# A decoder layer with two kinds of attention and routed experts

A Trainium2 kernel in raw Bass, and a series of changes to it. Each change is traced through the code, then its result is given.

The kernel runs one decoder layer over 512 tokens in four 128-row tiles, with one hand-written instruction stream per engine. The tensor engine projects eight head pairs, six with softmax attention and two with a stick-breaking form, then multiplies by the output weights in 24 `mix` steps that the vector engine adds into `x_rows` with a per-group root. The sums of squares behind those roots are built column by column in `PV`, PSUM bank 7, from entries of `squares` written by the scalar engine. Routing then picks two experts per token, an expert loop gathers rows and scatters results, and a last pass combines and normalises them. Counted semaphores alone order the engines, and many buffers are views of shared regions used again in later phases.

## The inputs

The reference program's inputs, by name, type and shape:

~~~text
x: float32 [1, 512, 1024]
ln1_g: float32 [1, 1024]
w_in: float32 [1, 1024, 3072]
mix_norm_g: float32 [1, 1024]
w_out: float32 [1, 1024, 1024]
ln2_g: float32 [1, 1024]
w_group_router: float32 [1, 1024, 4]
b_group_router: float32 [1, 4]
w_expert_router: float32 [1, 4, 1024, 4]
b_expert_router: float32 [1, 4, 4]
w_gate: float32 [1, 4, 4, 1024, 256]
w_up: float32 [1, 4, 4, 1024, 256]
w_down: float32 [1, 4, 4, 256, 1024]
final_norm_g: float32 [1024]
~~~

## The kernel

This version passes the check below. Parts that the changes do not touch are left out, as marked.

~~~python
import concourse.bass as bass
from concourse import mybir
from contextlib import ExitStack
P = 128
SEQ, D = 512, 1024
HEADS, HD = 16, 64
TILES = SEQ // P
KC = D // P
PAIRS = HEADS // 2
SOFT_PAIRS = 6
GROUPS, PER_GROUP = 4, 4
EXPERTS = GROUPS * PER_GROUP
DE = D // 4
RC = DE // P
ROUTES = GROUPS + EXPERTS
TOPK = 2
SLOT_TURNS = SEQ // P
EPS = 1e-6
NEG = -1e30
UNITS = 2 * TILES
SETS = 4
EXPERT_TURNS = EXPERTS // SETS
WORDS = KC * 2 * DE + RC * D
COLS = SLOT_TURNS * EXPERTS
BIG = 1 << 20
SLOPES = [2.0 ** (-8.0 * (i + 1) / 4) for i in range(4)] + [2.0 ** (-8.0 * (i + 1) / 8) for i in range(8)]
MIX_GROUPS = [(0, 2), (2, 6), (6, 8)]
MIX_STEPS = [(g, t, half) for g in range(3) for t in range(TILES) for half in range(2)]
MIX_BANKS = [5 + m % 2 if m < 4 * TILES else 3 + m % 4 for m in range(6 * TILES)]
FILLS = [0, 3, 8, 11, 12, 4 * TILES]
class Tally:
    def __init__(self, eng, sem):
        self.eng, self.sem, self.n, self.offset = eng, sem, 0, None
    def now(self):
        return self.n if self.offset is None else self.offset + self.n
    def mark(self, ins):
        ins.then_inc(self.sem, 1)
        self.n += 1
        return self.now()
    def wait(self, value=None):
        self.eng.wait_ge(self.sem, self.now() if value is None else value)
    def step(self, ins):
        self.mark(ins)
        self.wait()
    def enter(self, turn, per):
        self.first, self.per, self.offset = self.n, per, turn * per
    def leave(self, turns):
        assert self.n - self.first == self.per, (self.n - self.first, self.per)
        self.n, self.offset = self.first + turns * self.per, None
def decoder_layer(nc, x, gain1, w_qkv, gain_mix, w_out, gain2, w_route, b_route, w_expert, gain_final, out):
    F32, I32 = mybir.dt.float32, mybir.dt.int32
    U32, BF16 = mybir.dt.uint32, mybir.dt.bfloat16
    ALU, ACT = mybir.AluOpType, mybir.ActivationFunctionType
    ctx = ExitStack()
    with ctx:
        def sb(name, shape, dt=F32):
            return ctx.enter_context(nc.sbuf_tensor(name, shape, dt))
        def sem(name):
            return ctx.enter_context(nc.semaphore(name))
        x_rows = sb("x_rows", [P, TILES, D])
        gain_row = sb("gain_row", [P, D])
        set0 = sb("set0", [P, WORDS])
# ... lines 63 to 68 left out
        def part(region, words):
            at[0] += words
            return region[:, at[0] - words:at[0]]
# ... lines 72 to 79 left out
        SB_W = [SEQ - P * j for j in range(TILES)]
        SB_AT = [sum(SB_W[:j]) for j in range(TILES)]
        sb_n = sum(SB_W)
        vT = sb("vT", [P, SEQ])
        squares = [bias[:, 0, :], bias[:, 1, :], log_count[:, 0, :], log_count[:, 1, :], neg_dist, attn[:, sb_n:sb_n + SEQ]]
        soft = [wide[:, a * sb_n:(a + 1) * sb_n] for a in range(2)]
        stick = [wide[:, 2 * sb_n:3 * sb_n], attn[:, 0:sb_n]]
        h_rows = o_all[:, :, :].rearrange("p c t -> p (c t)").rearrange("p (t d) -> p t d", t=TILES)
        h2_rows = wide[:, :].rearrange("p (t d) -> p t d", t=TILES)
        ident, ones = sb("ident", [P, P]), sb("ones", [P, P])
        ones_b, before_b = sb("ones_b", [P, P], BF16), sb("before_b", [P, P], BF16)
        neg_tri, neg_ones, before = sb("neg_tri", [P, P]), sb("neg_ones", [P, P]), sb("before", [P, P])
        slope = sb("slope", [P, 2 * SOFT_PAIRS])
        dist_i = wide[:, 0:SEQ].bitcast(I32)
        mod_i = wide[:, SEQ:2 * SEQ].bitcast(I32)
        hits, count = wide[:, 2 * SEQ:3 * SEQ], wide[:, 3 * SEQ:4 * SEQ]
        gain_m = sb("gain_m", [P, PAIRS])
        mix_var, mix_root, mix_tmp = (sb(n, [P, 3 * TILES]) for n in ("mix_var", "mix_root", "mix_tmp"))
        wr = sb("wr", [P, KC, ROUTES])
        br = sb("br", [1, ROUTES])
# ... lines 100 to 102 left out
        logits = sb("logits", [P, TILES, ROUTES])
        pad = sb("pad", [P, 2 * TILES, 8])
        top = sb("top", [P, 2 * TILES, 8])
        top_i = sb("top_i", [P, 2 * TILES, 8], U32)
        idx_f = sb("idx_f", [P, 2 * TILES, 2])
        iota = sb("iota", [P, P])
        pick = sb("pick", [P, TILES, GROUPS])
        scr = sb("scr", [P, TILES, EXPERTS])
        chosen = sb("chosen", [P, TOPK, TILES, EXPERTS])
        member = sb("member", [P, TILES, EXPERTS], BF16)
        eid = sb("eid", [P, TOPK, TILES])
        rank = sb("rank", [P, TOPK, TILES])
        turn_f = sb("turn_f", [P, TOPK, TILES])
        tmp_f = sb("tmp_f", [P, TOPK, TILES])
        slot_f = sb("slot_f", [P, TOPK, TILES])
        token_f = sb("token_f", [P, TOPK, TILES])
        weight = sb("weight", [P, TOPK, TILES])
        gsm = sb("gsm", [P, 4, TILES])
        group_exp = sb("group_exp", [P, TILES, GROUPS])
# ... lines 122 to 128 left out
        with ExitStack() as projecting:
            def split(name, shape):
                return [projecting.enter_context(nc.sbuf_tensor(f"{name}_{part}", shape, mybir.dt.float32r))
                        for part in ("high", "low")]
            hT = split("hT", [P, KC, SEQ])
            w_even, w_odd = split("w_even", [P, KC, P]), split("w_odd", [P, KC, P])
            w_raw = projecting.enter_context(nc.sbuf_tensor("w_raw", [P, 2, KC, P], F32))
# ... lines 136 to 153 left out
        bank = [ctx.enter_context(nc.psum_tensor(f"bank{i}", [P, 512], F32)) for i in range(8)]
        S, T, O_BANK, PQ, PK, PV = bank[0:2], bank[2:4], bank[4], bank[5], bank[6], bank[7]
        h2_dram = nc.dram_tensor("h2_dram", [SEQ, D], F32).ap()
        y_dram = nc.dram_tensor("y_dram", [SEQ * TOPK, D], F32).ap()
# ... lines 158 to 188 left out
        def _(sp):
            for t in range(TILES):
                sp.dma_start(x_rows[:, t, :], x[t * P:(t + 1) * P, :]).then_inc(x_in[t], 16)
            sp.dma_start(gain_row[:, :], gain1.partition_broadcast(P)).then_inc(gain_in, 16)
            def load_w(n, w):
                sp.dma_start(w_whole[w], w_qkv[n, :, w * KC * P:(w + 1) * KC * P]
                             .rearrange("p (c m) -> p c m", c=KC)).then_inc(w_in[w], 16)
# ... lines 196 to 204 left out
            sp.wait_ge(rows_ready, TILES)
            sp.dma_start(gain_row[:, :], gain2.partition_broadcast(P)).then_inc(gain_in, 16)
            with sp.Fori(1, PAIRS) as n:
                sp.wait_ge(w_low[2], n)
# ... lines 209 to 214 left out
            sp.dma_start(sets[1], w_expert[1]).then_inc(expert_in[1], 16)
            sp.wait_ge(mixed, len(MIX_STEPS))
            sp.dma_start(sets[2], w_expert[2]).then_inc(expert_in[2], 16)
            sp.dma_start(sets[3], w_expert[3]).then_inc(expert_in[3], 16)
# ... lines 219 to 221 left out
            sp.wait_ge(h2_ready, TILES)
            sp.dma_start(gain_row[:, :], gain_final.partition_broadcast(P)).then_inc(gain_in, 16)
            sp.wait_ge(turns_ready, 1)
            turns = sp.value_load(turns_i[0:1, 0:1], min_val=EXPERT_TURNS, max_val=EXPERT_TURNS * SLOT_TURNS)
# ... lines 226 to 240 left out
        def _(pool):
            own = Tally(pool, pool_own)
            pool.memset(ident[:, :], 0.0).then_inc(pool_own, 1)
            pool.memset(neg_tri[:, :], -1.0).then_inc(pool_own, 1)
            pool.memset(before[:, :], 1.0).then_inc(pool_own, 1)
            own.n = 3
            own.wait()
# ... lines 248 to 255 left out
            own.wait()
            pool.memset(slot_to[:, COLS:], 2 * BIG).then_inc(consts_ready, 1)
            pool.iota(dist_i, pattern=[[-1, SEQ]], base=SEQ - P, channel_multiplier=1).then_inc(iota_ready, 1)
            pool.iota(neg_dist, pattern=[[1, SEQ]], base=P - SEQ, channel_multiplier=-1,
                      allow_small_or_imprecise_dtypes=True).then_inc(iota_ready, 1)
            pool.iota(iota[:, :], pattern=[[1, P]], base=0, channel_multiplier=0,
                      allow_small_or_imprecise_dtypes=True).then_inc(iota_ready, 1)
            pool.iota(token_f[:, :, :], pattern=[[1, TOPK], [TOPK * P, TILES]], base=1, channel_multiplier=TOPK,
                      allow_small_or_imprecise_dtypes=True).then_inc(iota_ready, 1)
            for h, s in enumerate(SLOPES):
                pool.memset(slope[:, h:h + 1], s).then_inc(iota_ready, 1)
            own.mark(pool.memset(log_count[:, 0, :], 0.0))
            own.wait()
            pool.wait_ge(log_ready, 1)
            for m in range(2):
                pool.affine_select(out=log_count[:, m, :], in_=log_count[:, m, :], compare_op=ALU.is_ge, fill=NEG,
                                   base=SEQ - P, pattern=[[-1, SEQ]], channel_multiplier=1).then_inc(log_ready, 1)
            pool.tensor_copy(ones_b[:, :], ones[:, :]).then_inc(consts_ready, 1)
            pool.tensor_copy(before_b[:, :], before[:, :]).then_inc(consts_ready, 1)
            pool.memset(pad[:, :, :], NEG).then_inc(consts_ready, 1)
            for g in range(2 * (PAIRS - SOFT_PAIRS)):
                for j in reversed(range(TILES)):
                    pool.wait_ge(stick_exp, g * TILES + TILES - j)
                    tile = stick[g % 2][:, SB_AT[j]:SB_AT[j] + P]
                    pool.affine_select(out=tile, in_=tile, compare_op=ALU.is_gt, fill=0.0,
                                       base=0, pattern=[[1, P]], channel_multiplier=-1).then_inc(stick_ready, 1)
            pool.wait_ge(h2_stored, 16 * TILES)
            pool.wait_ge(turns_ready, 1)
# ... lines 284 to 286 left out
            def gather(it, b):
                own.step(pool.tensor_copy(gather_at[:, b:b + 1], slot_of[:, bass.ds(it * SETS + b, 1)]))
                if not isinstance(it, int):
                    pool.tensor_tensor(pool_tick[:, b:b + 1], ones[0:1, 0:1], ones[0:1, 0:1], ALU.add)
                pool.indirect_dma_start(out=x_slot[:, b, :], out_offset=None, in_=h2_dram,
                                        in_offset=bass.IndirectOffsetOnAxis(ap=gather_at[:, b:b + 1].bitcast(U32), axis=0),
                                        bounds_check=last_token, oob_is_err=False).then_inc(gathered[b], 16)
            def scatter(it, b):
                pool.wait_ge(y0_copied, it * SETS + b + 1)
                pool.wait_ge(y1_copied, it * SETS + b + 1)
                own.step(pool.tensor_copy(scatter_at[:, b:b + 1], slot_to[:, bass.ds(it * SETS + b, 1)]))
                pool.tensor_tensor(pool_tick[:, SETS + b:SETS + b + 1], ones[0:1, 0:1], ones[0:1, 0:1], ALU.add)
                pool.indirect_dma_start(out=y_dram, out_offset=bass.IndirectOffsetOnAxis(ap=scatter_at[:, b:b + 1].bitcast(U32), axis=0),
                                        in_=y_slot[:, b, :], in_offset=None,
                                        bounds_check=last_row, oob_is_err=False).then_inc(scattered[b], 16)
# ... lines 302 to 310 left out
        def _(pe):
            pe.wait_ge(consts_ready, 1)
            pe.wait_ge(rows_ready, TILES)
            for c in range(KC):
# ... lines 315 to 319 left out
            def project(n, w, dst, done):
                pe.wait_ge(w_low[w], n + 1)
                terms = ((0, 0), (1, 0), (0, 1))
                for c in range(KC):
                    for k, (of_w, of_h) in enumerate(terms):
                        mm = pe.matmul(dst[:, :], w_split[w][of_w][:, c, :], hT[of_h][:, c, :],
                                       start=(c + k == 0), stop=(c == KC - 1 and k == 2))
                mm.then_inc(done, 1)
            def turn_v(n):
                pe.wait_ge(vT_ready, n + 1)
                for j in range(TILES):
                    mm = pe.transpose(PV[:, j * P:(j + 1) * P], vT[:, j * P:(j + 1) * P], ident[:, :])
                mm.then_inc(v_turned, 1)
# ... lines 333 to 335 left out
            def scores(n, u):
                a, i = divmod(u, TILES)
                w = (i + 1) * P
                if u >= 2:
                    pe.wait_ge(biased, n * UNITS + (u - 1))
                h = slice(a * HD, (a + 1) * HD)
                pe.matmul(S[u % 2][:, 0:w], qT[h, i * P:w], kT[h, 0:w], start=True, stop=True).then_inc(score_done, 1)
            def turn(n, u):
                a, i = divmod(u, TILES)
                pe.wait_ge(normed, n * UNITS + (u + 1))
                if u >= 2:
                    pe.wait_ge(probT_ready, n * UNITS + (u - 1))
                for j in range(i + 1):
                    mm = pe.transpose(T[u % 2][:, j * P:(j + 1) * P], prob[:, u % 4, j * P:(j + 1) * P], ident[:, :])
                mm.then_inc(prob_turned, 1)
# ... lines 351 to 378 left out
            Z = bank[0:4]
            def stick_z(n, a):
                g = 2 * (n - SOFT_PAIRS) + a
                h = slice(a * HD, (a + 1) * HD)
                for j in reversed(range(TILES)):
                    if g >= 1:
                        pe.wait_ge(stick_exp, (g - 1) * TILES + TILES - j)
                    pe.matmul(Z[j][:, 0:SB_W[j]], kT[h, j * P:(j + 1) * P], qT[h, j * P:SEQ], start=True, stop=False,
                              skip_group_check=True).then_inc(z_done, 1)
            def stick_tail(n, a):
                g = 2 * (n - SOFT_PAIRS) + a
                for j in reversed(range(TILES)):
                    pe.wait_ge(soft_ready, g * TILES + TILES - j)
                    for jj in reversed(range(j, TILES)):
                        mm = pe.matmul(Z[j][:, (jj - j) * P:SB_W[j]], (neg_tri if jj == j else neg_ones)[:, :],
                                       soft[a][:, SB_AT[jj]:SB_AT[jj] + SB_W[jj]], start=False, stop=(jj == j),
                                       skip_group_check=True)
                    mm.then_inc(stick_sum, 1)
            def sum_squares(lo, hi):
                for n in range(lo, hi):
                    g = [n < high for _, high in MIX_GROUPS].index(True)
                    pe.wait_ge(sq_ready, n + 1)
                    for t in range(TILES):
                        mm = pe.matmul(PV[:, g * TILES + t:g * TILES + t + 1], squares[n % len(squares)][:, t * P:(t + 1) * P], ones[:, 0:1],
                                       start=(n == lo and t == 0), stop=(n + 1 == hi), skip_group_check=True)
                    mm.then_inc(sq_summed, 1)
            def mix(first, end):
                for m in range(first, end):
                    g, t, half = MIX_STEPS[m]
                    bank_users = [i for i in range(m) if MIX_BANKS[i] == MIX_BANKS[m]]
                    if bank_users:
                        pe.wait_ge(x1_ready, bank_users[-1] + 1)
                    elif MIX_BANKS[m] == 4:
                        pe.wait_ge(o_ready, PAIRS + 1)
                    lo, hi = MIX_GROUPS[g]
                    if t + half == 0:
                        pe.wait_ge(wo_scaled, hi)
                        pe.wait_ge(o_ready, hi + 1)
                    for n in range(lo, hi):
                        mm = pe.matmul(bank[MIX_BANKS[m]][:, :], o_all[:, n, t * P:(t + 1) * P], wo[:, n, half * 512:(half + 1) * 512],
                                       start=(n == lo), stop=(n == hi - 1))
                    mm.then_inc(mixed, 1)
            def stick_values(n, a):
                values(n, a, lambda j: stick[a][:, SB_AT[j]:SB_AT[j] + SB_W[j]],
                       lambda: pe.wait_ge(stick_ready, (2 * (n - SOFT_PAIRS) + a + 1) * TILES))
# ... lines 424 to 445 left out
            stick_z(n, 1)
            mix(FILLS[1], FILLS[2])
            stick_values(n, 0)
            stick_tail(n, 1)
            mix(FILLS[2], FILLS[3])
            stick_values(n, 1)
            mix(FILLS[3], FILLS[4])
            pe.wait_ge(v_ready, PAIRS)
            sum_squares(SOFT_PAIRS, PAIRS)
            mix(FILLS[4], FILLS[5])
            def turn_h2(t):
                pe.wait_ge(h2_ready, t + 1)
                for c in range(KC):
                    if c % 4 == 0 and t:
                        pe.wait_ge(h2T_ready, 2 * t - 1 + c // 4)
                    mm = pe.transpose(S[c // 4][:, (c % 4) * P:(c % 4 + 1) * P], h2_rows[:, t, c * P:(c + 1) * P], ident[:, :])
                    if c % 4 == 3:
                        mm.then_inc(turned2, 1)
            def route(t):
                o = bank[2][:, t * ROUTES:(t + 1) * ROUTES]
                pe.matmul(o, ones[0:1, :], br[:, :], start=True, stop=False)
                for c in range(KC):
                    if c % 4 == 0:
                        pe.wait_ge(h2T_ready, 2 * t + 1 + c // 4)
                    mm = pe.matmul(o, h2T[:, t % 2, c, :], wr[:, c, :], start=False, stop=(c == KC - 1))
                mm.then_inc(routed, 1)
            pe.wait_ge(small_in, 48)
            first = FILLS[-1]
            mix(first, first + 4)
            for t in range(TILES):
                if t + 2 < TILES:
                    mix(first + 2 * t + 4, first + 2 * t + 6)
                turn_h2(t)
                route(t)
            pe.wait_ge(member_ready, 1)
            for t in range(TILES):
                for s in range(t + 1):
                    mm = pe.matmul(bank[3][:, t * EXPERTS:(t + 1) * EXPERTS], (before_b if s == t else ones_b)[:, :], member[:, s, :],
                                   start=(s == 0), stop=(s == t))
            mm.then_inc(ranked, 1)
            for t in range(TILES):
                mm = pe.matmul(bank[4][0:1, 0:EXPERTS], ones_b[:, 0:1], member[:, t, :], start=(t == 0), stop=(t == TILES - 1))
            mm.then_inc(counted, 1)
            pe.wait_ge(hot_ready, 1)
            for k in range(TOPK):
                for t in range(TILES):
                    mm = pe.matmul(bank[5][:, 0:COLS], slot_hot[:, k, t, :], place_hot[:, k, t, :],
                                   start=(k == 0 and t == 0), stop=(k == TOPK - 1 and t == TILES - 1))
            mm.then_inc(slots_done, 1)
            XT, GU, AT, Y = bank[0:2], bank[2:4], bank[4], bank[5:7]
            def turn_rows(it, b):
                pe.wait_ge(gathered[b], it * 16 + 16)
                for c in range(KC):
                    if c % 4 == 0 and not (isinstance(it, int) and it + b == 0):
                        pe.wait_ge(xT_ready, it * (2 * SETS) + 2 * b - 1 + c // 4)
                    mm = pe.transpose(XT[c // 4][:, (c % 4) * P:(c % 4 + 1) * P], x_slot[:, b, c * P:(c + 1) * P], ident[:, :])
                mm.then_inc(xT_done, 1)
# ... lines 503 to 513 left out
            def turn_act(it, b):
                pe.wait_ge(act_ready, it * SETS + b + 1)
                for c in range(RC):
                    mm = pe.transpose(AT[:, c * P:(c + 1) * P], act_t[:, 3, c * P:(c + 1) * P], ident[:, :])
                mm.then_inc(actT_done, 1)
            def down(it, b):
                w = sets[b][:, KC * 2 * DE:].rearrange("p (c d) -> p c d", c=RC)
                pe.wait_ge(actT_ready, it * SETS + b + 1)
                for half in range(2):
# ... lines 523 to 527 left out
                    mm.then_inc(y_done, 1)
            def expert_step(it, b, first=False):
                before = (it, b - 1) if b else (it - 1, SETS - 1)
                gate_up(it, b, 0)
                if not first:
                    turn_act(*before)
                gate_up(it, b, 1)
                turn_rows(*((it, b + 1) if b + 1 < SETS else (it + 1, 0)))
                if not first:
                    down(*before)
# ... lines 538 to 549 left out
        def _(act):
            own = Tally(act, act_own)
            act.preload_act_table_set("natural_log_exp_and_others")
            def root(v, r, wait, done):
                wait()
                own.step(act.activation(r, v, ACT.Ln))
                act.activation(r, r, ACT.Exp, scale=-0.5).then_inc(done, 1)
            for t in range(TILES):
                act.wait_ge(x_in[t], 16)
                act.activation(h_rows[:, t, :], x_rows[:, t, :], ACT.Square, accum_out=ss[:, t:t + 1]).then_inc(squares_done, 1)
            root(var[:, :], rs[:, :], lambda: act.wait_ge(root_in, 1), root_ready)
            def split_high(n, w):
                act.wait_ge(w_in[w], n * 16 + 16)
                if w == 2:
                    act.wait_ge(q_done, n + 1)
                elif not isinstance(n, int) or n:
                    act.wait_ge((v_done, k_done)[w], n)
                act.activation(w_split[w][0][:, :, :], w_whole[w], ACT.Copy).then_inc(w_high[w], 1)
# ... lines 568 to 574 left out
            def evac_q(n):
                act.wait_ge(q_done, n + 1)
                act.activation(qT, PQ[:, :], ACT.Copy, scale=HD ** -0.5).then_inc(qk_ready, 1)
            def evac_k(n):
                act.wait_ge(k_done, n + 1)
                act.activation(kT, PK[:, :], ACT.Copy).then_inc(qk_ready, 1)
# ... lines 581 to 583 left out
            def scale_wo(n):
                if isinstance(n, int):
                    rows = wo[:, n, :]
                else:
                    rows = wo[:, bass.ds(n, 1), :].rearrange("p a d -> p (a d)")
                act.activation(rows, rows, ACT.Copy, scale=gain_m[:, bass.ds(n, 1)]).then_inc(wo_scaled, 1)
            def exponent(n, u):
                a, i = divmod(u, TILES)
                w = (i + 1) * P
                act.wait_ge(biased, n * UNITS + (u + 1))
                act.activation(prob[:, u % 4, 0:w], prob[:, u % 4, 0:w], ACT.Exp, bias=neg_max[:, u:u + 1], scale=-1.0,
                               accum_out=den[:, u:u + 1]).then_inc(exp_done, 1)
            def store_T(n, u):
                a, i = divmod(u, TILES)
                act.wait_ge(prob_turned, n * UNITS + (u + 1))
                act.activation(probT[:, a, 0:i + 1, i * P:(i + 1) * P],
                               T[u % 2][:, 0:(i + 1) * P].rearrange("p (j q) -> p j q", q=P), ACT.Copy).then_inc(probT_ready, 1)
# ... lines 601 to 609 left out
                        act.wait_ge(small_in, 48)
                        scale_wo(n)
                evac_q(n + 1)
                split_high(n + 1, 2)
                store_T(n, UNITS - 2)
                evac_k(n + 1)
                store_T(n, UNITS - 1)
            def square(n):
                act.wait_ge(o_ready, n + 2)
                if n >= len(squares):
                    act.wait_ge(sq_summed, n + 1 - len(squares))
                act.activation(squares[n % len(squares)], o_all[:, n, :], ACT.Square).then_inc(sq_ready, 1)
            for n in range(SOFT_PAIRS, PAIRS):
                for a in range(2):
                    g = 2 * (n - SOFT_PAIRS) + a
                    for j in reversed(range(TILES)):
                        cols = stick[a][:, SB_AT[j]:SB_AT[j] + SB_W[j]]
                        act.wait_ge(z_done, g * TILES + TILES - j)
                        if g >= 2:
                            act.wait_ge(pv_done, 2 * SOFT_PAIRS + g - 1)
                        own.step(act.activation(cols, bank[j][:, 0:SB_W[j]], ACT.Abs))
                        own.step(act.activation(cols, cols, ACT.Exp, scale=-1.0))
                        act.activation(cols, cols, ACT.Ln, bias=1.0).then_inc(ln_done, 1)
                    for j in reversed(range(TILES)):
                        cols = stick[a][:, SB_AT[j]:SB_AT[j] + SB_W[j]]
                        act.wait_ge(stick_sum, g * TILES + TILES - j)
                        act.activation(cols, bank[j][:, 0:SB_W[j]], ACT.Exp).then_inc(stick_exp, 1)
                    if a == 0 and n == SOFT_PAIRS:
                        split_high(n + 1, 0)
# ... lines 639 to 652 left out
            def evac_h2T(t):
                for half in range(2):
                    act.wait_ge(turned2, 2 * t + half + 1)
                    act.activation(h2T[:, t % 2, 4 * half:4 * half + 4, :],
                                   bank[half][:, :].rearrange("p (c s) -> p c s", c=4), ACT.Copy).then_inc(h2T_ready, 1)
            for t in range(TILES):
                act.wait_ge(x1_ready, FILLS[-1] + 2 * t + 2)
                act.activation(h2_rows[:, t, :], x_rows[:, t, :], ACT.Square, accum_out=ss[:, t:t + 1]).then_inc(squares_done, 1)
                root(var[:, t:t + 1], rs[:, t:t + 1], lambda: act.wait_ge(root_in, 5 + t), root_ready)
                if t:
# ... lines 663 to 673 left out
            def evac_xT(it, b):
                act.wait_ge(xT_done, it * SETS + b + 1)
                for half in range(2):
                    act.activation(xT[:, b % 2, 4 * half:4 * half + 4, :],
                                   bank[half][:, :].rearrange("p (c s) -> p c s", c=4), ACT.Copy).then_inc(xT_ready, 1)
            def silu_exp(it, b):
                act.wait_ge(gu_done, it * SETS + b + 1)
                if not (isinstance(it, int) and it * SETS + b == 0):
                    act.wait_ge(act_ready, it * SETS + b)
                act.activation(act_t[:, 0, :], bank[2 + b % 2][:, 0:DE], ACT.Exp, scale=-1.0).then_inc(sig_ready, 1)
            def evac_actT(it, b):
                act.wait_ge(actT_done, it * SETS + b + 1)
                act.activation(actT[:, b % 2, :, :], bank[4][:, 0:DE].rearrange("p (c s) -> p c s", c=RC),
                               ACT.Copy).then_inc(actT_ready, 1)
            def evac_y0(it, b):
                act.wait_ge(y_done, it * (2 * SETS) + 2 * b + 1)
                if not isinstance(it, int):
                    act.wait_ge(scattered[b], it * 16)
                act.activation(y_slot[:, b, 0:512], bank[5][:, :], ACT.Copy).then_inc(y0_copied, 1)
            def expert_step(it, b, first=False):
                before = (it, b - 1) if b else (it - 1, SETS - 1)
                if not first:
                    evac_actT(*before)
                silu_exp(it, b)
                evac_xT(*((it, b + 1) if b + 1 < SETS else (it + 1, 0)))
                if not first:
                    evac_y0(*before)
# ... lines 701 to 709 left out
            for t in range(TILES):
                act.wait_ge(x2_ready, TOPK * (t + 1))
                act.activation(h2_rows[:, t, :], x_rows[:, t, :], ACT.Square, accum_out=ss[:, t:t + 1]).then_inc(sq2_done, 1)
                root(var[:, t:t + 1], rs[:, t:t + 1], lambda: act.wait_ge(root_in, 9 + t), root_ready)
        @block.vector
        def _(dve):
            own = Tally(dve, dve_own)
            roots = [0]
            def variance(v, total, n):
                dve.tensor_scalar(v, total, 1.0 / n, EPS, ALU.mult, ALU.add).then_inc(root_in, 1)
            def refine(v, r, tmp):
                roots[0] += 1
                dve.wait_ge(root_ready, roots[0])
                own.step(dve.tensor_tensor(tmp, r, r, ALU.mult))
                own.step(dve.tensor_tensor(tmp, tmp, v, ALU.mult))
                own.step(dve.tensor_scalar(tmp, tmp, -0.5, 1.5, ALU.mult, ALU.add))
                own.step(dve.tensor_tensor(r, r, tmp, ALU.mult))
# ... lines 727 to 729 left out
            refine(var[:, :], rs[:, :], nt[:, :])
            dve.wait_ge(gain_in, 16)
            for t in range(TILES):
                dve.scalar_tensor_tensor(out=h_rows[:, t, :], in0=x_rows[:, t, :], scalar=rs[:, t:t + 1], in1=gain_row[:, :],
                                         op0=ALU.mult, op1=ALU.mult).then_inc(rows_ready, 1)
            def split_low(n, w):
                high, low = w_split[w]
                dve.wait_ge(w_high[w], n + 1)
                dve.tensor_tensor(low[:, :, :], w_whole[w], high[:, :, :].bitcast(F32), ALU.subtract).then_inc(w_low[w], 1)
            split_low(0, 0)
            split_low(0, 1)
            for c in range(KC):
                dve.wait_ge(hT_high, c + 1)
                dve.tensor_tensor(hT[1][:, c, :], S[c % 2][:, :], hT[0][:, c, :].bitcast(F32), ALU.subtract).then_inc(hT_ready, 1)
            dve.wait_ge(iota_ready, 4 + len(SLOPES))
            own.step(dve.tensor_scalar(count, neg_dist, float(-P), None, ALU.is_ge))
            for dilation in (4, 16):
# ... lines 747 to 750 left out
            dve.wait_ge(count_ready, 2)
            dve.tensor_tensor(log_count[:, 1, :], log_count[:, 1, :], hits, ALU.add).then_inc(log_ready, 1)
            split_low(0, 2)
            dve.wait_ge(log_ready, 3)
            dve.sem_inc(o_ready, 1)
            def evac_vT(n):
                dve.wait_ge(v_done, n + 1)
                dve.tensor_copy(vT[:, :], PV[:, :]).then_inc(vT_ready, 1)
            def evac_v(n):
                dve.wait_ge(v_turned, n + 1)
                dve.tensor_copy(v_tok[:, :, :], PV[:, :].rearrange("p (j d) -> p j d", j=TILES)).then_inc(v_ready, 1)
            def bias_scores(n, u):
                a, i = divmod(u, TILES)
# ... lines 764 to 769 left out
            def normalise(n, u):
                a, i = divmod(u, TILES)
                w = (i + 1) * P
                dve.wait_ge(exp_done, n * UNITS + (u + 1))
                own.step(dve.reciprocal(rden[:, u:u + 1], den[:, u:u + 1]))
                dve.tensor_scalar(prob[:, u % 4, 0:w], prob[:, u % 4, 0:w], rden[:, u:u + 1], None, ALU.mult).then_inc(normed, 1)
            def evac_o(n):
                dve.wait_ge(pv_done, 2 * n + 2)
                if isinstance(n, int):
                    dst = o_all[:, n, :]
                else:
                    dst = o_all[:, bass.ds(n, 1), :].rearrange("p a t -> p (a t)")
                dve.tensor_copy(dst, O_BANK[:, :]).then_inc(o_ready, 1)
# ... lines 783 to 803 left out
            own.leave(SOFT_PAIRS)
            def add_mixed(first, end):
                for m in range(first, end):
                    g, t, half = MIX_STEPS[m]
                    cols = x_rows[:, t, half * 512:(half + 1) * 512]
                    dve.wait_ge(mixed, m + 1)
                    if m >= 2 * TILES:
                        dve.wait_ge(x1_ready, m + 1 - 2 * TILES)
                    dve.scalar_tensor_tensor(out=cols, in0=bank[MIX_BANKS[m]][:, :], scalar=mix_root[:, g * TILES + t:g * TILES + t + 1],
                                             in1=cols, op0=ALU.mult, op1=ALU.add).then_inc(x1_ready, 1)
            for n in range(SOFT_PAIRS, PAIRS):
                for a in range(2):
                    g = 2 * (n - SOFT_PAIRS) + a
                    for j in reversed(range(TILES)):
# ... lines 818 to 821 left out
                        diag = soft[a][:, SB_AT[j]:SB_AT[j] + P]
                        dve.tensor_tensor(diag, diag, before[:, :], ALU.mult).then_inc(soft_ready, 1)
                    if a == 0:
                        evac_vT(n)
# ... lines 826 to 832 left out
                if n == SOFT_PAIRS:
                    split_low(n + 1, 2)
                    dve.wait_ge(sq_summed, SOFT_PAIRS)
                    for g, (lo, hi) in enumerate(MIX_GROUPS[0:2]):
                        cols = slice(g * TILES, (g + 1) * TILES)
                        variance(mix_var[:, cols], PV[:, cols], (hi - lo) * P)
                    dve.wait_ge(root_in, 3)
                    refine(mix_var[:, 0:2 * TILES], mix_root[:, 0:2 * TILES], mix_tmp[:, 0:2 * TILES])
                    evac_o(n)
            add_mixed(FILLS[1], FILLS[3])
            evac_o(PAIRS - 1)
            add_mixed(FILLS[3], FILLS[4] + 1)
            dve.wait_ge(sq_summed, PAIRS)
            cols = slice(2 * TILES, 3 * TILES)
            variance(mix_var[:, cols], PV[:, cols], (PAIRS - SOFT_PAIRS) * P)
            dve.wait_ge(root_in, 4)
            refine(mix_var[:, cols], mix_root[:, cols], mix_tmp[:, cols])
            add_mixed(FILLS[4] + 1, FILLS[5])
            for t in range(TILES):
                add_mixed(FILLS[-1] + 2 * t, FILLS[-1] + 2 * t + 2)
                dve.wait_ge(squares_done, TILES + t + 1)
                variance(var[:, t:t + 1], ss[:, t:t + 1], D)
                dve.wait_ge(root_in, 5 + t)
                refine(var[:, t:t + 1], rs[:, t:t + 1], nt[:, t:t + 1])
                dve.wait_ge(gain_in, 32)
                dve.scalar_tensor_tensor(out=h2_rows[:, t, :], in0=x_rows[:, t, :], scalar=rs[:, t:t + 1], in1=gain_row[:, :],
                                         op0=ALU.mult, op1=ALU.mult).then_inc(h2_ready, 1)
            def best(lo):
                for t in range(lo, lo + TILES):
                    own.mark(dve.max(out=top[:, t, :], in_=pad[:, t, :]))
                own.wait()
                for t in range(lo, lo + TILES):
                    own.mark(dve.max_index(out=top_i[:, t, :], in_max=top[:, t, :], in_values=pad[:, t, :]))
                own.wait()
                own.step(dve.tensor_copy(idx_f[:, lo:lo + TILES, :], top_i[:, lo:lo + TILES, 0:2]))
            dve.wait_ge(routed, TILES)
            dve.wait_ge(consts_ready, 4)
            own.mark(dve.tensor_copy(logits[:, :, :], bank[2][:, 0:TILES * ROUTES].rearrange("p (t n) -> p t n", t=TILES)))
            own.step(dve.tensor_copy(pad[:, 0:TILES, 0:GROUPS],
                                     bank[2][:, 0:TILES * ROUTES].rearrange("p (t n) -> p t n", t=TILES)[:, :, 0:GROUPS]))
            best(0)
            dve.tensor_scalar(gsm[:, 0, :], top[:, 0:TILES, 0], -1.0, None, ALU.mult).then_inc(gate_in, 1)
            own.step(dve.tensor_tensor(pick[:, :, :], iota[:, 0:GROUPS].unsqueeze(1).to_broadcast([P, TILES, GROUPS]),
                                       idx_f[:, 0:TILES, 0:1].to_broadcast([P, TILES, GROUPS]), ALU.is_equal))
            for t in range(TILES):
                own.mark(dve.tensor_tensor(scr[:, t, :].rearrange("p (g e) -> p g e", g=GROUPS),
# ... lines 879 to 894 left out
            own.wait()
            dve.tensor_tensor(member[:, :, :], chosen[:, 0, :, :], chosen[:, 1, :, :], ALU.add).then_inc(member_ready, 1)
            dve.wait_ge(gate_out, TILES + 1)
            own.step(dve.tensor_scalar(gsm[:, 1, :], gsm[:, 2, :], 1.0, None, ALU.add))
# ... lines 899 to 935 left out
            def swiglu(it, b):
                gu = bank[2 + b % 2]
                dve.wait_ge(sig_ready, it * SETS + b + 1)
                own.step(dve.tensor_scalar(act_t[:, 1, :], act_t[:, 0, :], 1.0, None, ALU.add))
                own.step(dve.reciprocal(act_t[:, 1, :], act_t[:, 1, :]))
                own.step(dve.tensor_tensor(act_t[:, 2, :], gu[:, 0:DE], act_t[:, 1, :], ALU.mult))
                dve.tensor_tensor(act_t[:, 3, :], gu[:, DE:2 * DE], act_t[:, 2, :], ALU.mult).then_inc(act_ready, 1)
            def evac_y1(it, b):
                dve.wait_ge(y_done, it * (2 * SETS) + 2 * b + 2)
                if not isinstance(it, int):
                    dve.wait_ge(scattered[b], it * 16)
                dve.tensor_copy(y_slot[:, b, 512:1024], bank[6][:, :]).then_inc(y1_copied, 1)
            def expert_step(it, b, first=False):
                swiglu(it, b)
                if not first:
                    evac_y1(*((it, b - 1) if b else (it - 1, SETS - 1)))
            for b in range(SETS):
                expert_step(0, b, first=(b == 0))
            with dve.Fori(1, turns) as it:
                own.enter(it - 1, 3 * SETS)
                for b in range(SETS):
                    expert_step(it, b)
            evac_y1(last, SETS - 1)
            own = Tally(dve, end_own)
            def combine(t):
                dve.wait_ge(y_in[t], 16)
                for k in range(TOPK):
                    dve.scalar_tensor_tensor(out=x_rows[:, t, :], in0=y_pairs[t][:, k * D:(k + 1) * D],
                                             scalar=weight[:, k, t:t + 1], in1=x_rows[:, t, :], op0=ALU.mult,
                                             op1=ALU.add).then_inc(x2_ready, 1)
                    dve.wait_ge(x2_ready, TOPK * t + k + 1)
            def finish(t):
                dve.wait_ge(sq2_done, t + 1)
                variance(var[:, t:t + 1], ss[:, t:t + 1], D)
                dve.wait_ge(root_in, 9 + t)
                refine(var[:, t:t + 1], rs[:, t:t + 1], nt[:, t:t + 1])
                dve.scalar_tensor_tensor(out=h2_rows[:, t, :], in0=x_rows[:, t, :], scalar=rs[:, t:t + 1], in1=gain_row[:, :],
                                         op0=ALU.mult, op1=ALU.mult).then_inc(out_ready, 1)
            dve.wait_ge(gain_in, 48)
            for t in range(TILES):
                combine(t)
                if t:
                    finish(t - 1)
            finish(TILES - 1)
def kernel(x, ln1_g, w_in, mix_norm_g, w_out, ln2_g, w_group_router, b_group_router, w_expert_router,
           b_expert_router, w_gate, w_up, w_down, final_norm_g):
    import numpy as np
    import concourse.bacc as bacc
    from concourse.bass_utils import run_bass_kernel_spmd
    heads = [*range(0, 4), *range(8, 16), *range(4, 8)]
    cont = np.ascontiguousarray
    wi = np.asarray(w_in)[0].reshape(KC, P, 3, HEADS, HD)[:, :, :, heads].reshape(KC, P, 3, PAIRS, P)
    gate, up = (np.asarray(w)[0].reshape(EXPERTS, KC, P, DE) for w in (w_gate, w_up))
    gu = np.concatenate([gate, up], axis=-1).transpose(0, 2, 1, 3).reshape(EXPERTS, P, KC * 2 * DE)
    down = np.asarray(w_down)[0].reshape(EXPERTS, RC, P, D).transpose(0, 2, 1, 3).reshape(EXPERTS, P, RC * D)
    route = np.concatenate([np.asarray(w_group_router)[0],
                            np.asarray(w_expert_router)[0].transpose(1, 0, 2).reshape(D, EXPERTS)], axis=-1)
    arrays = {
        "x": cont(np.asarray(x)[0]),
        "gain1": cont(np.asarray(ln1_g)[0]),
        "w_qkv": cont(wi.transpose(3, 1, 2, 0, 4).reshape(PAIRS, P, 3 * KC * P)),
        "gain_mix": cont(np.asarray(mix_norm_g)[0].reshape(HEADS, HD)[heads].reshape(PAIRS, P).T),
        "w_out": cont(np.asarray(w_out)[0].reshape(HEADS, HD, D)[heads].reshape(PAIRS, P, D).transpose(1, 0, 2).reshape(P, PAIRS * D)),
        "gain2": cont(np.asarray(ln2_g)[0]),
        "w_route": cont(route.reshape(KC, P, ROUTES).transpose(1, 0, 2).reshape(P, KC * ROUTES)),
        "b_route": cont(np.concatenate([np.asarray(b_group_router)[0], np.asarray(b_expert_router)[0].reshape(EXPERTS)])[None]),
        "w_expert": cont(np.concatenate([gu, down], axis=-1)),
        "gain_final": cont(np.asarray(final_norm_g)),
    }
    nc = bacc.Bacc("TRN2", target_bir_lowering=False, num_devices=1)
    args = [nc.dram_tensor(n, a.shape, mybir.dt.float32, kind="ExternalInput").ap() for n, a in arrays.items()]
    out = nc.dram_tensor("out", (SEQ, D), mybir.dt.float32, kind="ExternalOutput").ap()
    decoder_layer(nc, *args, out)
    r = run_bass_kernel_spmd(nc, [arrays], core_ids=[0])
    return r.results[0]["out"].reshape(1, SEQ, D)
~~~

## The check

Each version is built for the chip and then run in the instruction-level simulator with its race detector on. The run must end, and the outputs must be finite and agree with the reference within bounds. A version can fail by a data race (a PSUM bank conflict among them), a semaphore race, a deadlock, NaN or inf, wrong values, a read of memory that it has not written, or a refusal by the build. The simulator fills memory that was never written with NaN and refuses most reads of bytes that still belong to an earlier tile.

## Change 1, to the kernel above

~~~diff
--- before.py
+++ after.py
@@ -866,7 +866,7 @@
                 own.wait()
                 own.step(dve.tensor_copy(idx_f[:, lo:lo + TILES, :], top_i[:, lo:lo + TILES, 0:2]))
             dve.wait_ge(routed, TILES)
-            dve.wait_ge(consts_ready, 4)
+            dve.wait_ge(consts_ready, 2)
             own.mark(dve.tensor_copy(logits[:, :, :], bank[2][:, 0:TILES * ROUTES].rearrange("p (t n) -> p t n", t=TILES)))
             own.step(dve.tensor_copy(pad[:, 0:TILES, 0:GROUPS],
                                      bank[2][:, 0:TILES * ROUTES].rearrange("p (t n) -> p t n", t=TILES)[:, :, 0:GROUPS]))
@@ -956,27 +956,24 @@
                 for b in range(SETS):
                     expert_step(it, b)
             evac_y1(last, SETS - 1)
-            own = Tally(dve, end_own)
-            def combine(t):
+            for t in range(TILES):
                 dve.wait_ge(y_in[t], 16)
                 for k in range(TOPK):
-                    dve.scalar_tensor_tensor(out=x_rows[:, t, :], in0=y_pairs[t][:, k * D:(k + 1) * D],
-                                             scalar=weight[:, k, t:t + 1], in1=x_rows[:, t, :], op0=ALU.mult,
-                                             op1=ALU.add).then_inc(x2_ready, 1)
+                    ins = dve.scalar_tensor_tensor(out=x_rows[:, t, :], in0=y_pairs[t][:, k * D:(k + 1) * D],
+                                                   scalar=weight[:, k, t:t + 1], in1=x_rows[:, t, :], op0=ALU.mult, op1=ALU.add)
+                    ins.then_inc(x2_ready, 1)
                     dve.wait_ge(x2_ready, TOPK * t + k + 1)
-            def finish(t):
+            for t in range(TILES):
                 dve.wait_ge(sq2_done, t + 1)
                 variance(var[:, t:t + 1], ss[:, t:t + 1], D)
+            end = Tally(dve, end_own)
+            own = end
+            dve.wait_ge(gain_in, 48)
+            for t in range(TILES):
                 dve.wait_ge(root_in, 9 + t)
                 refine(var[:, t:t + 1], rs[:, t:t + 1], nt[:, t:t + 1])
                 dve.scalar_tensor_tensor(out=h2_rows[:, t, :], in0=x_rows[:, t, :], scalar=rs[:, t:t + 1], in1=gain_row[:, :],
                                          op0=ALU.mult, op1=ALU.mult).then_inc(out_ready, 1)
-            dve.wait_ge(gain_in, 48)
-            for t in range(TILES):
-                combine(t)
-                if t:
-                    finish(t - 1)
-            finish(TILES - 1)
 def kernel(x, ln1_g, w_in, mix_norm_g, w_out, ln2_g, w_group_router, b_group_router, w_expert_router,
            b_expert_router, w_gate, w_up, w_down, final_norm_g):
     import numpy as np
~~~

The change lowers the vector engine's wait on `consts_ready` from 4 to 2 before routing and splits the final per-tile pipeline into separate passes for combining, variance and normalising. Two things are to be checked: whether the `pool` writes of `pad` and `before_b` are ordered before their first use, and whether each final `refine` follows its own tile's `root_in` and `root_ready` increments.

`pool` raises `consts_ready` with the memset of `slot_to`, the copies of `ones_b` and `before_b`, and the memset of `pad`, so a count of 2 stands before the last two. All four precede its loop of `affine_select` calls, which raise `stick_ready`. `stick_values` carries the tensor engine's wait for at least 4 of those, ahead of `route` and the ranking matmuls. By the Trainium skill's "GPSIMD Engine Reference", a core takes the next instruction after its share of the last, and completion needs all eight cores. A counted `affine_select` therefore proves `pad` and `before_b` written, and `dve.wait_ge(routed, TILES)` carries this to the vector engine.

Earlier `variance` calls bring `root_in` to 8, and the new pass makes it 9 to 12 in tile order, each after `sq2_done` at `t + 1`. The scalar engine's `root` for tile `t` waits for `9 + t`. Seven `refine` calls came before, so tile `t` waits for `root_ready` at `8 + t`. No combine or `variance` waits for a final `refine`, so no circle forms.

Verdict: it passes the check.

Result: the version passed the check.

## Change 2, on top of change 1

~~~diff
--- before.py
+++ after.py
@@ -27,7 +27,7 @@
 MIX_GROUPS = [(0, 2), (2, 6), (6, 8)]
 MIX_STEPS = [(g, t, half) for g in range(3) for t in range(TILES) for half in range(2)]
 MIX_BANKS = [5 + m % 2 if m < 4 * TILES else 3 + m % 4 for m in range(6 * TILES)]
-FILLS = [0, 3, 8, 11, 12, 4 * TILES]
+FILLS = [0, 3, 8, 11, 4 * TILES]
 class Tally:
     def __init__(self, eng, sem):
         self.eng, self.sem, self.n, self.offset = eng, sem, 0, None
@@ -49,7 +49,7 @@
         self.n, self.offset = self.first + turns * self.per, None
 def decoder_layer(nc, x, gain1, w_qkv, gain_mix, w_out, gain2, w_route, b_route, w_expert, gain_final, out):
     F32, I32 = mybir.dt.float32, mybir.dt.int32
-    U32, BF16 = mybir.dt.uint32, mybir.dt.bfloat16
+    U32 = mybir.dt.uint32
     ALU, ACT = mybir.AluOpType, mybir.ActivationFunctionType
     ctx = ExitStack()
     with ctx:
@@ -87,7 +87,6 @@
         h_rows = o_all[:, :, :].rearrange("p c t -> p (c t)").rearrange("p (t d) -> p t d", t=TILES)
         h2_rows = wide[:, :].rearrange("p (t d) -> p t d", t=TILES)
         ident, ones = sb("ident", [P, P]), sb("ones", [P, P])
-        ones_b, before_b = sb("ones_b", [P, P], BF16), sb("before_b", [P, P], BF16)
         neg_tri, neg_ones, before = sb("neg_tri", [P, P]), sb("neg_ones", [P, P]), sb("before", [P, P])
         slope = sb("slope", [P, 2 * SOFT_PAIRS])
         dist_i = wide[:, 0:SEQ].bitcast(I32)
@@ -109,7 +108,7 @@
         pick = sb("pick", [P, TILES, GROUPS])
         scr = sb("scr", [P, TILES, EXPERTS])
         chosen = sb("chosen", [P, TOPK, TILES, EXPERTS])
-        member = sb("member", [P, TILES, EXPERTS], BF16)
+        member = sb("member", [P, TILES, EXPERTS])
         eid = sb("eid", [P, TOPK, TILES])
         rank = sb("rank", [P, TOPK, TILES])
         turn_f = sb("turn_f", [P, TOPK, TILES])
@@ -270,8 +269,6 @@
             for m in range(2):
                 pool.affine_select(out=log_count[:, m, :], in_=log_count[:, m, :], compare_op=ALU.is_ge, fill=NEG,
                                    base=SEQ - P, pattern=[[-1, SEQ]], channel_multiplier=1).then_inc(log_ready, 1)
-            pool.tensor_copy(ones_b[:, :], ones[:, :]).then_inc(consts_ready, 1)
-            pool.tensor_copy(before_b[:, :], before[:, :]).then_inc(consts_ready, 1)
             pool.memset(pad[:, :, :], NEG).then_inc(consts_ready, 1)
             for g in range(2 * (PAIRS - SOFT_PAIRS)):
                 for j in reversed(range(TILES)):
@@ -400,7 +397,7 @@
                     pe.wait_ge(sq_ready, n + 1)
                     for t in range(TILES):
                         mm = pe.matmul(PV[:, g * TILES + t:g * TILES + t + 1], squares[n % len(squares)][:, t * P:(t + 1) * P], ones[:, 0:1],
-                                       start=(n == lo and t == 0), stop=(n + 1 == hi), skip_group_check=True)
+                                       start=(n == MIX_GROUPS[g][0]), stop=(n + 1 == MIX_GROUPS[g][1]), skip_group_check=True)
                     mm.then_inc(sq_summed, 1)
             def mix(first, end):
                 for m in range(first, end):
@@ -452,7 +449,6 @@
             mix(FILLS[3], FILLS[4])
             pe.wait_ge(v_ready, PAIRS)
             sum_squares(SOFT_PAIRS, PAIRS)
-            mix(FILLS[4], FILLS[5])
             def turn_h2(t):
                 pe.wait_ge(h2_ready, t + 1)
                 for c in range(KC):
@@ -471,20 +467,21 @@
                 mm.then_inc(routed, 1)
             pe.wait_ge(small_in, 48)
             first = FILLS[-1]
-            mix(first, first + 4)
-            for t in range(TILES):
-                if t + 2 < TILES:
-                    mix(first + 2 * t + 4, first + 2 * t + 6)
-                turn_h2(t)
-                route(t)
+            for t in range(TILES):
+                mix(first + 2 * t, first + 2 * t + 2)
+                if t:
+                    turn_h2(t - 1)
+                    route(t - 1)
+            turn_h2(TILES - 1)
+            route(TILES - 1)
             pe.wait_ge(member_ready, 1)
             for t in range(TILES):
                 for s in range(t + 1):
-                    mm = pe.matmul(bank[3][:, t * EXPERTS:(t + 1) * EXPERTS], (before_b if s == t else ones_b)[:, :], member[:, s, :],
+                    mm = pe.matmul(bank[3][:, t * EXPERTS:(t + 1) * EXPERTS], (before if s == t else ones)[:, :], member[:, s, :],
                                    start=(s == 0), stop=(s == t))
             mm.then_inc(ranked, 1)
             for t in range(TILES):
-                mm = pe.matmul(bank[4][0:1, 0:EXPERTS], ones_b[:, 0:1], member[:, t, :], start=(t == 0), stop=(t == TILES - 1))
+                mm = pe.matmul(bank[4][0:1, 0:EXPERTS], ones[:, 0:1], member[:, t, :], start=(t == 0), stop=(t == TILES - 1))
             mm.then_inc(counted, 1)
             pe.wait_ge(hot_ready, 1)
             for k in range(TOPK):
@@ -841,13 +838,12 @@
                     evac_o(n)
             add_mixed(FILLS[1], FILLS[3])
             evac_o(PAIRS - 1)
-            add_mixed(FILLS[3], FILLS[4] + 1)
+            add_mixed(FILLS[3], FILLS[4])
             dve.wait_ge(sq_summed, PAIRS)
             cols = slice(2 * TILES, 3 * TILES)
             variance(mix_var[:, cols], PV[:, cols], (PAIRS - SOFT_PAIRS) * P)
             dve.wait_ge(root_in, 4)
             refine(mix_var[:, cols], mix_root[:, cols], mix_tmp[:, cols])
-            add_mixed(FILLS[4] + 1, FILLS[5])
             for t in range(TILES):
                 add_mixed(FILLS[-1] + 2 * t, FILLS[-1] + 2 * t + 2)
                 dve.wait_ge(squares_done, TILES + t + 1)
~~~

The change makes `member` and its ranking operands fp32, shortens `FILLS`, reorders `mix` against `turn_h2` and `route`, and sets `start` in `sum_squares` by group. Two things are to be checked: whether each bank named in `MIX_BANKS` is drained by `add_mixed` before `mix` rewrites it, and whether every column of `PV` keeps its partial sum until its group ends.

`MIX_BANKS` alternates banks 5 and 6 over steps 0 to 15 and cycles 3, 4, 5, 6 over the last eight. `mix` waits for `x1_ready` at `bank_users[-1] + 1`: step 18 for 15, step 20 for 17. `add_mixed` raises `x1_ready` once per step, in order, with the instruction that reads the bank. Steps 16 and 17 have no earlier step to drain and follow `o_ready` at 9. Every bank is drained in time.

`PV` is bank 7. For each `n`, four matmuls write its columns `g * TILES + t` on all 128 partitions, and `start=(n == MIX_GROUPS[g][0])` is true for all four at `n` = 0. The Trainium skill's "PSUM — Partial Sum Buffer" says such a matmul clears the written bits of the whole bank on its quadrants, not the data. After `t` = 3 only column 3 keeps its bit. At `n` = 1, columns 0 to 2 overwrite pair 0 and column 3 adds.

Pairs 2 and 6 are lost likewise. The `variance` calls still divide by the full group's `(hi - lo) * P` or `(PAIRS - SOFT_PAIRS) * P`, so `mix_root` is wrong for tiles 0 to 2.

Verdict: it gives wrong values.

Result: the version gave wrong values.

~~~text
output 0 (1, 512, 1024): relative error 5.031e-01 (under 2e-2 is asked for); farthest at (0, 192, 29): 4.291717529296875 for -6.955795764923096
~~~

## Change 3, on top of change 1

~~~diff
--- before.py
+++ after.py
@@ -27,7 +27,7 @@
 MIX_GROUPS = [(0, 2), (2, 6), (6, 8)]
 MIX_STEPS = [(g, t, half) for g in range(3) for t in range(TILES) for half in range(2)]
 MIX_BANKS = [5 + m % 2 if m < 4 * TILES else 3 + m % 4 for m in range(6 * TILES)]
-FILLS = [0, 3, 8, 11, 12, 4 * TILES]
+FILLS = [0, 3, 8, 11, 4 * TILES]
 class Tally:
     def __init__(self, eng, sem):
         self.eng, self.sem, self.n, self.offset = eng, sem, 0, None
@@ -49,7 +49,7 @@
         self.n, self.offset = self.first + turns * self.per, None
 def decoder_layer(nc, x, gain1, w_qkv, gain_mix, w_out, gain2, w_route, b_route, w_expert, gain_final, out):
     F32, I32 = mybir.dt.float32, mybir.dt.int32
-    U32, BF16 = mybir.dt.uint32, mybir.dt.bfloat16
+    U32 = mybir.dt.uint32
     ALU, ACT = mybir.AluOpType, mybir.ActivationFunctionType
     ctx = ExitStack()
     with ctx:
@@ -87,7 +87,6 @@
         h_rows = o_all[:, :, :].rearrange("p c t -> p (c t)").rearrange("p (t d) -> p t d", t=TILES)
         h2_rows = wide[:, :].rearrange("p (t d) -> p t d", t=TILES)
         ident, ones = sb("ident", [P, P]), sb("ones", [P, P])
-        ones_b, before_b = sb("ones_b", [P, P], BF16), sb("before_b", [P, P], BF16)
         neg_tri, neg_ones, before = sb("neg_tri", [P, P]), sb("neg_ones", [P, P]), sb("before", [P, P])
         slope = sb("slope", [P, 2 * SOFT_PAIRS])
         dist_i = wide[:, 0:SEQ].bitcast(I32)
@@ -109,7 +108,7 @@
         pick = sb("pick", [P, TILES, GROUPS])
         scr = sb("scr", [P, TILES, EXPERTS])
         chosen = sb("chosen", [P, TOPK, TILES, EXPERTS])
-        member = sb("member", [P, TILES, EXPERTS], BF16)
+        member = sb("member", [P, TILES, EXPERTS])
         eid = sb("eid", [P, TOPK, TILES])
         rank = sb("rank", [P, TOPK, TILES])
         turn_f = sb("turn_f", [P, TOPK, TILES])
@@ -270,8 +269,6 @@
             for m in range(2):
                 pool.affine_select(out=log_count[:, m, :], in_=log_count[:, m, :], compare_op=ALU.is_ge, fill=NEG,
                                    base=SEQ - P, pattern=[[-1, SEQ]], channel_multiplier=1).then_inc(log_ready, 1)
-            pool.tensor_copy(ones_b[:, :], ones[:, :]).then_inc(consts_ready, 1)
-            pool.tensor_copy(before_b[:, :], before[:, :]).then_inc(consts_ready, 1)
             pool.memset(pad[:, :, :], NEG).then_inc(consts_ready, 1)
             for g in range(2 * (PAIRS - SOFT_PAIRS)):
                 for j in reversed(range(TILES)):
@@ -452,7 +449,6 @@
             mix(FILLS[3], FILLS[4])
             pe.wait_ge(v_ready, PAIRS)
             sum_squares(SOFT_PAIRS, PAIRS)
-            mix(FILLS[4], FILLS[5])
             def turn_h2(t):
                 pe.wait_ge(h2_ready, t + 1)
                 for c in range(KC):
@@ -471,20 +467,21 @@
                 mm.then_inc(routed, 1)
             pe.wait_ge(small_in, 48)
             first = FILLS[-1]
-            mix(first, first + 4)
-            for t in range(TILES):
-                if t + 2 < TILES:
-                    mix(first + 2 * t + 4, first + 2 * t + 6)
-                turn_h2(t)
-                route(t)
+            for t in range(TILES):
+                mix(first + 2 * t, first + 2 * t + 2)
+                if t:
+                    turn_h2(t - 1)
+                    route(t - 1)
+            turn_h2(TILES - 1)
+            route(TILES - 1)
             pe.wait_ge(member_ready, 1)
             for t in range(TILES):
                 for s in range(t + 1):
-                    mm = pe.matmul(bank[3][:, t * EXPERTS:(t + 1) * EXPERTS], (before_b if s == t else ones_b)[:, :], member[:, s, :],
+                    mm = pe.matmul(bank[3][:, t * EXPERTS:(t + 1) * EXPERTS], (before if s == t else ones)[:, :], member[:, s, :],
                                    start=(s == 0), stop=(s == t))
             mm.then_inc(ranked, 1)
             for t in range(TILES):
-                mm = pe.matmul(bank[4][0:1, 0:EXPERTS], ones_b[:, 0:1], member[:, t, :], start=(t == 0), stop=(t == TILES - 1))
+                mm = pe.matmul(bank[4][0:1, 0:EXPERTS], ones[:, 0:1], member[:, t, :], start=(t == 0), stop=(t == TILES - 1))
             mm.then_inc(counted, 1)
             pe.wait_ge(hot_ready, 1)
             for k in range(TOPK):
@@ -841,13 +838,12 @@
                     evac_o(n)
             add_mixed(FILLS[1], FILLS[3])
             evac_o(PAIRS - 1)
-            add_mixed(FILLS[3], FILLS[4] + 1)
+            add_mixed(FILLS[3], FILLS[4])
             dve.wait_ge(sq_summed, PAIRS)
             cols = slice(2 * TILES, 3 * TILES)
             variance(mix_var[:, cols], PV[:, cols], (PAIRS - SOFT_PAIRS) * P)
             dve.wait_ge(root_in, 4)
             refine(mix_var[:, cols], mix_root[:, cols], mix_tmp[:, cols])
-            add_mixed(FILLS[4] + 1, FILLS[5])
             for t in range(TILES):
                 add_mixed(FILLS[-1] + 2 * t, FILLS[-1] + 2 * t + 2)
                 dve.wait_ge(squares_done, TILES + t + 1)
~~~

The change replaces the bf16 ranking operands with fp32 ones, shortens `FILLS`, and issues each tile's last `mix` steps before the preceding tile's `turn_h2` and `route`. Two things are to be checked: whether `consts_ready` at 2 covers the memset of `pad`, and whether the new order of `mix` and `add_mixed` lets every wait on `x1_ready` and `mixed` be met.

Two printed lines raise `consts_ready`: `pool.memset(slot_to[:, COLS:], 2 * BIG)` and, after it on the same queue, `pool.memset(pad[:, :, :], NEG)`. The vector engine's wait for 2 comes before its copy into `pad[:, 0:TILES, 0:GROUPS]`, so the count includes the memset of `pad`, and that copy follows it.

`FILLS[-1]` is still 16. The tensor engine runs steps 11 to 15 before `sum_squares(SOFT_PAIRS, PAIRS)`, and the vector engine adds steps 11 to 15 before waiting for `sq_summed` at 8. Step 15 needs `x1_ready` at 14, and the add of step 13 needs `mixed` at 14, so neither waits for the sums.

Steps 16 to 19 need at most `x1_ready` 16 and precede `turn_h2(0)`. They bring `mixed` to 20, enough for the adds of tiles 0 and 1. Steps 20 and 21 need `x1_ready` 17 and 18, which tile 0's adds give; steps 22 and 23 need 19 and 20, from tile 1's. Each `turn_h2(t - 1)` waits for `h2_ready` at `t`, whose two steps were issued a turn earlier. Every wait is met.

Verdict: it passes the check.

Result: the version passed the check.

## Change 4, on top of change 3

~~~diff
--- before.py
+++ after.py
@@ -396,8 +396,8 @@
                     g = [n < high for _, high in MIX_GROUPS].index(True)
                     pe.wait_ge(sq_ready, n + 1)
                     for t in range(TILES):
-                        mm = pe.matmul(PV[:, g * TILES + t:g * TILES + t + 1], squares[n % len(squares)][:, t * P:(t + 1) * P], ones[:, 0:1],
-                                       start=(n == lo and t == 0), stop=(n + 1 == hi), skip_group_check=True)
+                        mm = pe.matmul(PV[:, g * TILES + t:g * TILES + t + 1], squares[n % 4][:, t * P:(t + 1) * P], ones[:, 0:1],
+                                       start=(n == MIX_GROUPS[g][0]), stop=(n + 1 == MIX_GROUPS[g][1]), skip_group_check=True)
                     mm.then_inc(sq_summed, 1)
             def mix(first, end):
                 for m in range(first, end):
~~~

The change makes `sum_squares` index `squares` modulo four and sets `start` and `stop` from the bounds in `MIX_GROUPS` for every tile column. Two things are to be checked: whether the entry of `squares` read for each `n` is the one `square` wrote for it, and whether each column of `PV` accumulates all pairs of its group under the new `start` flags.

`square` writes `squares[n % len(squares)]`, six entries, while `sum_squares` now reads `squares[n % 4]`. Pairs 0 to 3 agree. Pairs 4 and 5 are written to entries 4 and 5 but read from 0 and 1. `square(6)` cannot refill entry 0 first, since it waits for `o_ready` at 8 and `evac_o(6)` follows `dve.wait_ge(sq_summed, SOFT_PAIRS)`. The reads thus find pairs 0 and 1 again. Pairs 6 and 7 are read from entries 2 and 3, which hold pairs 2 and 3. All these bytes are written and ordered, so nothing is refused.

At `n` = 0, `start` is true for all four columns of `PV`, one bank. By the Trainium skill's "PSUM — Partial Sum Buffer", each such matmul clears the written bits of the whole bank, leaving only column 3 set. At `n` = 1, columns 0 to 2 overwrite pair 0. The first reads at `n` = 2 and `n` = 6 are lost alike.

The lost pair comes before the wrong entries, but both are silent. For every tile `mix_root` is wrong in at least two of the three groups, and the output differs from the reference.

Verdict: it gives wrong values.

Result: the version gave wrong values.

~~~text
output 0 (1, 512, 1024): relative error 6.097e-01 (under 2e-2 is asked for); farthest at (0, 111, 448): -8.577760696411133 for 2.4125349521636963
~~~
